# A change to a kernel

A Trainium2 kernel in raw Bass for eight cores. Each change is traced through the code before it is run; then its result is given, and at the end why.

## The inputs

From the reference program:

~~~python
D_MODEL = 1024
BATCH = 4
SEQ = 4096
DEPTH = 2
DEC_BATCH = 32
DEC_SEQ = 32
PAST_LEN = 4096
CHUNK = 64
N_MIXERS = 2
N_ATTN_LAYERS = (DEPTH + 1) // 2
N_GMLP_LAYERS = DEPTH // 2
HEAD_DIM = 64
N_HEADS = D_MODEL // HEAD_DIM
N_KV_HEADS = 4
GQA_GROUP = N_HEADS // N_KV_HEADS
WINDOW = 128
WIN_CHUNKS = WINDOW // CHUNK
QKV_DIM = (N_HEADS + 2 * N_KV_HEADS) * HEAD_DIM
GMLP_CHUNK = 128
GMLP_HALF = 3 * D_MODEL
GMLP_GROUPS = 8
GMLP_GROUP_DIM = GMLP_HALF // GMLP_GROUPS
D_FF = 4 * D_MODEL
PLE_DIM = 256
EPS = 1e-6
NEG_INF = -1e30
kernel_name = 'hybrid_swa_sink_gmlp_stream_step'
def setup_inputs(seed: int = 0) -> dict:
    key = jax.random.key(seed)
    ks = jax.random.split(key, 24)
    f32 = jnp.float32
    nrm = lambda k, shape, scale: jax.random.normal(k, shape, f32) * scale
    win_rows = min(WINDOW, PAST_LEN)
    return {
        'x_prompt': nrm(ks[0], (BATCH, SEQ, D_MODEL), 1.0),
        'x_sample': nrm(ks[1], (DEC_BATCH, DEC_SEQ, D_MODEL), 1.0),
        'p_prompt': nrm(ks[2], (DEPTH, BATCH, SEQ, PLE_DIM), 1.0),
        'p_sample': nrm(ks[3], (DEPTH, DEC_BATCH, DEC_SEQ, PLE_DIM), 1.0),
        'cache_k': nrm(ks[4], (N_ATTN_LAYERS, DEC_BATCH, win_rows, N_KV_HEADS, HEAD_DIM), 1.0),
        'cache_v': nrm(ks[5], (N_ATTN_LAYERS, DEC_BATCH, win_rows, N_KV_HEADS, HEAD_DIM), 1.0),
        'g_mix': 1.0 + nrm(ks[6], (DEPTH, D_MODEL), 0.05),
        'g_ffn': 1.0 + nrm(ks[7], (DEPTH, D_MODEL), 0.05),
        'g_ple': 1.0 + nrm(ks[8], (DEPTH, D_MODEL), 0.05),
        'attn_w_qkv': nrm(ks[9], (N_ATTN_LAYERS, D_MODEL, QKV_DIM), D_MODEL ** -0.5),
        'attn_q_norm': 1.0 + nrm(ks[10], (N_ATTN_LAYERS, HEAD_DIM), 0.05),
        'attn_k_norm': 1.0 + nrm(ks[11], (N_ATTN_LAYERS, HEAD_DIM), 0.05),
        'attn_sinks': nrm(ks[12], (N_ATTN_LAYERS, N_HEADS), 1.0),
        'attn_w_o': nrm(ks[13], (N_ATTN_LAYERS, N_HEADS * HEAD_DIM, D_MODEL), (N_HEADS * HEAD_DIM) ** -0.5),
        'gmlp_w_uv': nrm(ks[14], (N_GMLP_LAYERS, D_MODEL, 2 * GMLP_HALF), D_MODEL ** -0.5),
        'gmlp_v_norm': 1.0 + nrm(ks[15], (N_GMLP_LAYERS, GMLP_HALF), 0.05),
        'gmlp_w_s': nrm(ks[16], (N_GMLP_LAYERS, GMLP_GROUPS, GMLP_CHUNK, GMLP_CHUNK), 0.5 * GMLP_CHUNK ** -0.5),
        'gmlp_b_s': 1.0 + nrm(ks[17], (N_GMLP_LAYERS, GMLP_GROUPS, GMLP_CHUNK), 0.02),
        'gmlp_w_out': nrm(ks[18], (N_GMLP_LAYERS, GMLP_HALF, D_MODEL), GMLP_HALF ** -0.5),
        'ffn_w1': nrm(ks[19], (DEPTH, D_MODEL, D_FF), D_MODEL ** -0.5),
        'ffn_w2': nrm(ks[20], (DEPTH, D_FF, D_MODEL), D_FF ** -0.5),
        'ple_w_proj': nrm(ks[21], (DEPTH, PLE_DIM, D_MODEL), PLE_DIM ** -0.5),
        'ple_w_gate': nrm(ks[22], (DEPTH, D_MODEL, D_MODEL), D_MODEL ** -0.5),
    }
~~~

## The kernel

This version passes the check below. Parts that the changes do not touch are left out, as marked.

~~~python
from contextlib import ExitStack
import numpy as np
import concourse.bass as bass
import concourse.mybir as mybir
from concourse.bass_utils import run_bass_kernel_spmd
F32 = mybir.dt.float32
BF16 = mybir.dt.bfloat16
AF = mybir.ActivationFunctionType
ALU = mybir.AluOpType
AX = mybir.AxisListType
EPS = 1e-6
N_HEADS = 16
SLOPES = [2.0 ** (-8.0 * (h + 1) / N_HEADS) for h in range(N_HEADS)]
NEG = -32768.0
NST = 2
TPS = 8
TP = TPS * 128
TMAX = TP + 128
NTOK = NST * TP + 128
NWB = 6
SLOT = 4096
AW = 73728 // 2
CN_G = 0
CN_QK = 48
CN_QS = 50
CN_SINK = 58
CN_VG = 74
CN_N = 98
GCOL = {"n0": 0, "nh": 0, "gn": 8, "fn0": 16, "fn1": 24, "pn0": 32, "pn1": 40}
def groups_of(st):
    return [(0, 512), (512, 512)] + ([(TP, 128)] if st == NST - 1 else [])
def tiles_of(t0, n):
    return range(t0 // 128, (t0 + n) // 128)
def by_chunk(ph, gi):
    return ph in ("gn", "n0", "nh")
def pooled(ph, gi):
    return ph == "nh" or ph == "n0" and gi != 0
def norm_tail(st, ph, gi, lag=0):
    out = [[] for _ in range(lag)] + [([] if by_chunk(ph, gi) else [("nm", st, ph, gi)]) + [("rs", st, ph, gi)]]
    if not ph.startswith("fn"):
        out += [[("ap", st, ph, gi, c), ("ap", st, ph, gi, c + 1)] for c in range(0, 8, 2)]
    return out
def unslot(slots):
    return [s for slot in slots for s in slot]
def pairwise(x, y):
    n = max(len(x), len(y))
    return [(x[i] if i < len(x) else []) + (y[i] if i < len(y) else []) for i in range(n)]
def merged(*parts):
    live = [[list(p), float(t), 0.0] for p, t in parts]
    out = []
    while live:
        s = min(live, key=lambda x: x[2] / x[1])
        if not s[0]:
            live.remove(s)
            continue
        steps, cost = s[0].pop(0)
        s[2] += cost
        out += steps
    return out
def flat(bundles):
    return [s for steps, _ in bundles for s in steps]
def small(gi):
    return gi in ("h", 2)
def head_job(kind, st, gi, c):
    return (kind, st, gi, c // 4 * 4 if small(gi) else c)
def qkv_bundles(st, gi, n, halo=False):
# ... lines 67 to 90 left out
def pooled_norm(st, ph, gi):
    out = [[("psq", st, ph, gi, c)] for c in range(2)]
    out += [[("nm", st, ph, gi, c)] + ([("psq", st, ph, gi, c + 2)] if c < 6 else []) for c in range(8)]
    return out + norm_tail(st, ph, gi)
def doubled(slots):
    return [slots[i] + (slots[i + 1] if i + 1 < len(slots) else []) for i in range(0, len(slots), 2)]
def threaded(bundles, slots, first):
    out = []
    for i, (steps, cost) in enumerate(bundles):
        j = i - first
        out.append((steps + (slots[j] if 0 <= j < len(slots) else []), cost))
    return out + [(x, 512) for x in slots[max(0, len(bundles) - first):]]
def attn_bundles(st, tiles):
    units = [(t, g) for t in tiles for g in range(4)]
    out = []
    for i in range(len(units) + 3):
        if i < len(units):
            for half in range(2):
                out.append(([("sc", st) + units[i] + (half,)], 1024))
        if 2 <= i < len(units) + 2:
            out.append(([("pv", st) + units[i - 2]], 1024))
        if i >= 3 and units[i - 3][1] == 3:
            out.append(([("tr", st, units[i - 3][0])], 1024))
    return out
def sample_bundles(st):
    out = []
    for g in range(4):
        out += [([("ss", st, g, kt)], 1024) for kt in range(2)]
        if g:
            out.append(([("spv", st, g - 1)], 1300))
    out += [([], 1024), ([("spv", st, 3)], 1300), ([], 1024), ([("tr", st, TPS)], 1024)]
    return out
def wo_bundles(st, gi, n, wait=()):
    out = []
    for dc in range(8):
        out.append(([("wo", st, gi, dc, 0)], 4 * max(n, 128)))
        steps = [("wo", st, gi, dc, 1), ("cp", st, "fn0", gi, dc), ("sq", st, "fn0", gi, dc)]
        if dc == 1:
            steps += wait
        out.append((steps, 4 * max(n, 128)))
    return out, unslot(norm_tail(st, "fn0", gi))
def blocks8(kind, st, tag, ph, ng):
    seq = [(dc, gi) for dc in range(6) for gi in range(ng)] + [(dc, gi) for gi in range(ng) for dc in (6, 7)]
    out, wait = [], []
    for dc, gi in seq:
        out.append((kind, st) + tag + (dc, gi))
        out += wait
        if kind == "wx":
            out.append(("cp", st, ph, gi, dc))
        out.append(("sq", st, ph, gi, dc))
        wait = unslot(norm_tail(st, ph, gi)) if dc == 7 and gi == 0 else []
    return out, [norm_tail(st, ph, gi, gi if ng == 3 else 1) for gi in range(1, ng)]
def ffn_steps(st, l, wait):
    ng = len(groups_of(st))
    out = []
    for f in range(32):
        for gi in range(ng):
            out.append(("w1", st, l, f, gi))
            out += wait.pop(0) if wait else []
    more, tails = blocks8("w2", st, (l,), "pn%d" % l, ng)
    return out + more, tails
def ple_bundles(st, l, gi, n, wait):
    out = []
    for dc in range(8):
        steps = [("pg", st, l, gi, dc)]
        steps += wait.pop(0) if wait else []
        if l == 0 and dc >= 1:
            steps.append(("sq", st, "gn", gi, dc - 1))
        if l == 0 and dc >= 2:
            steps.append(("nm", st, "gn", gi, dc - 2))
        if dc == 7:
            steps += unslot(wait)
        out.append((steps, 10 * max(n, 128)))
    if l == 1:
        return out, []
    tail = norm_tail(st, "gn", gi)
    return out, [[("sq", st, "gn", gi, 7)], [("nm", st, "gn", gi, 6)], [("nm", st, "gn", gi, 7)] + tail[0]] + tail[1:]
def gate_bundles(st, l, tails):
    grp = groups_of(st)
    out, wait = [], tails[0]
    late = []
    if len(tails) > 1:
        wait, late = pairwise(wait, tails[1][:3]), tails[1][3:]
    for gi in range(len(grp)):
        bundles, wait = ple_bundles(st, l, gi, grp[gi][1], pairwise(wait, late) if gi == 1 else wait)
        out += [list(steps) for steps, _ in bundles]
    return out, wait
def rv_tiles(s):
    return [TPS] if s[2] == 2 else list(range(TPS))
def gmlp_steps(st, wait):
    grp = groups_of(st)
    ng = len(grp)
    out = []
    for gi in range(ng):
        for j in range(2):
            for t in tiles_of(*grp[gi]):
                out.append(("vv", st, gi, j, t))
                out += wait.pop(0) if wait else []
    order = [2, 0, 1] if ng == 3 else [0, 1]
    for j in range(2, 8):
        for gi in order:
# ... lines 192 to 207 left out
def unslot_pairs(tails):
    wait = []
    for t in tails:
        wait = pairwise(wait, t)
    return wait
def stage_order(st):
# ... lines 214 to 217 left out
    if st == 0:
        out.append(("clear", 0))
        for c in range(8):
            out += [("sq", 0, "n0", 0, c), ("nm", 0, "n0", 0, c)]
        out += unslot(norm_tail(0, "n0", 0))
        out += flat(threaded(qkv_bundles(0, 0, 512), doubled(pooled_norm(0, "nh", "h")), 9))
        out += flat(qkv_bundles(0, "h", 128, halo=True))
        rest = [(slot, 1600) for slot in pooled_norm(0, "n0", 1)]
    else:
        qkv = threaded(qkv_bundles(st, 0, 512), doubled(pooled_norm(st, "n0", 2)), 0)
        out += flat(threaded(qkv, pooled_norm(st, "n0", 1), 4))
        rest = []
# ... lines 230 to 239 left out
    else:
        out += merged((sample_bundles(st), 18000), (wo, 33000))
        wo, wait = wo_bundles(st, 2, 128, wait)
        out += flat(wo)
    steps, tails = ffn_steps(st, 0, [[], wait])
    out += steps
    gates, wait = gate_bundles(st, 0, tails)
    out += unslot(gates)
    steps, wait = gmlp_steps(st, wait)
    out += steps
    steps, tails = ffn_steps(st, 1, wait)
    out += steps
    gates, _ = gate_bundles(st, 1, tails)
    if not last:
        gates[1].append(("clear", 1))
        for c in range(8):
            gates[3 + c].append(("sq", 1, "n0", 0, c))
            gates[5 + c].append(("nm", 1, "n0", 0, c))
        for i, slot in enumerate(norm_tail(1, "n0", 0)):
            gates[(12, 13, 14, 14, 15)[i]] += slot
    return out + unslot(gates)
ORDER = [s for st in range(NST) for s in stage_order(st)]
class Count:
    def __init__(self):
        self.n = 0
        self.at = {}
    def mark(self, key):
        self.n += 1
        self.at[key] = self.n
    def __getitem__(self, key):
        return self.at[key]
WBLOCKS = []
# ... lines 272 to 281 left out
WIDX = {b: i for i, b in enumerate(WBLOCKS)}
def weights_of(s):
    k, st = s[0], s[1]
# ... lines 285 to 290 left out
    if k == "w1":
        return ["a%d%d" % (s[2], s[3] // 4)]
    if k == "w2":
        return ["b%d%d" % (s[2], s[3])]
    if k == "pg":
        return ["p%d" % s[2], "g%d%d" % (s[2], s[4] // 4)]
    if k == "vv":
        return ["v%d" % s[3]]
    if k == "uu":
        return ["u%d" % s[2]]
    if k == "wx":
        return ["x%d" % s[2]]
    return []
BANK = {}
FULL = {}
STAT = Count()
SQ = Count()
RING = {}
RINGREL = {}
PSQ = Count()
PRING = {}
SU = Count()
ACCREL = {}
RS = Count()
AP = Count()
NA = Count()
RH = Count()
AD = Count()
ADREL = {}
HID = Count()
H = Count()
PU = {}
PUREL = {}
PR = Count()
US = Count()
SSQ = Count()
RVD = Count()
RVA = Count()
GN = Count()
VG = Count()
WLAST = {}
def tabulate():
    used = [0] * 8
    filled = [0] * 8
    ring = {}
    def take(key, banks, name=None):
        name = name or tuple(banks)
        i = ring.get(name, 0)
        ring[name] = i + 1
        b = banks[i % len(banks)]
        used[b] += 1
        BANK[key] = (b, used[b])
        if key[0] not in ("rs", "hb"):
            filled[b] += 1
            FULL[key] = filled[b]
    pool = None
    pu = 0
    holder = {}
    user = {}
    nring = 0
    for s in ORDER:
        k, st = s[0], s[1]
        if k == "begin":
            pool = [0, 1, 2]
        elif k == "sq":
            SQ.mark(s)
            region = (2 if s[3] == "h" else s[3], s[2].startswith("pn"))
            if by_chunk(*s[2:4]):
                nring += 1
                RING[s] = nring
                RINGREL[nring] = ("nm",) + s[1:]
            elif s[4] == 0:
                ACCREL[s] = user.get(region)
            else:
                SU.mark(s)
                nring += 1
                RING[s] = nring
                RINGREL[nring] = s if s[4] < 7 else ("nm",) + s[1:4]
            if s[4] == 7 and region[1] and not by_chunk(*s[2:4]):
                user[region] = s
        elif k == "psq":
            PSQ.mark(s)
            PRING[PSQ.n] = ("nm",) + s[1:]
        elif k == "cp":
            NA.mark(s)
        elif k == "nm":
            bank = 5 if s[2] == "nh" else 3 if s[2] == "fn0" else 3 + s[3]
            if s[:4] == ("nm", 0, "n0", 1):
                bank = 2
            if len(s) == 4 or s[4] == 0:
                take(("rs",) + s[1:4], [bank])
            STAT.mark(s)
        elif k == "rs":
            RS.mark(s)
        elif k == "ap":
            AP.mark(s)
            user[2 if s[3] == "h" else s[3], False] = s
        elif k in ("kp", "qp"):
            if s[4] == 0:
                take(s[:4], [0, 1, 2, 6, 7] if s[2] == 0 else [0, 1] if s[2] == 2 else pool)
            else:
                hb = ("hb",) + s[:4]
                SQ.mark(hb)
                nring += 1
                RING[hb] = nring
                RINGREL[nring] = hb
        elif k == "hb":
            take(s, [3])
            STAT.mark(s)
            RH.mark(s)
            AD.mark(s)
            ADREL[AD.n] = ("job", s[1:])
        elif k == "vp":
            take(s, [0, 1, 2, 6, 7] if s[2] == 0 else [0, 1] if s[2] == 2 else pool)
        elif k == "sc":
            take(s, [4, 5] if s[2] < 4 else [4, 5, 2])
            PU[s] = (pu // 2 % 4, pu % 2)
# ... lines 408 to 410 left out
        elif k in ("pv", "spv"):
# ... lines 412 to 424 left out
        elif k == "w1":
            pool = [0, 1, 2, 6, 7]
            take(s, pool)
            AD.mark(s)
            HID.mark(s)
            ADREL[AD.n] = ("hid", s)
        elif k == "w2":
            take(s, pool)
            H.mark(s)
            user[s[4], False] = s
        elif k == "pg":
            take(s + ("p",), pool)
            take(s + ("g",), pool)
            AD.mark(s)
            H.mark(s)
            ADREL[AD.n] = ("h", s)
        elif k == "vv":
            take(s, pool)
            SSQ.mark(s)
        elif k == "rv":
            for t in rv_tiles(s):
                RVD.mark((st, t))
                if t == TPS:
                    for j in range(8):
# ... lines 449 to 464 left out
UKEY = {n: s[1:] for s, n in US.at.items()}
def build_program():
    nc = bass.Bass("TRN2", target_bir_lowering=False)
    def din(name, shape):
        return nc.dram_tensor(name, list(shape), F32, kind="ExternalInput").ap()
    def dout(name, shape):
        return nc.dram_tensor(name, list(shape), F32, kind="ExternalOutput").ap()
# ... lines 472 to 502 left out
    def sem(name):
        return es.enter_context(nc.semaphore(name))
    def sb(name, shape, dt):
        return es.enter_context(nc.sbuf_tensor(name, list(shape), dt))
    hT = sb("hT", [128, 8, TMAX], F32)
    nT = sb("nT", [128, 8, TMAX], BF16)
# ... lines 509 to 512 left out
    tph = [tp[:, 256 * i:256 * i + 256].bitcast(BF16) for i in range(2)]
    rs_t = sb("rstd", [128, TMAX], F32)
    bias4 = sb("bias4", [128, 6, 128], BF16)
    WtT = sb("WtT", [128, 2, 8, 128], BF16)
    bbc = sb("bbc", [128, 1024], F32)
    cnt = sb("cn_t", [128, CN_N], F32)
    gq = sb("gq", [128, 8], F32)
    esink = sb("esink", [128, 16], F32)
# ... lines 521 to 527 left out
    rcs = [sb(f"rcs{i}", [128, 4], F32) for i in range(3)]
    ssq_t = sb("ssq", [128, 72], F32)
    rsv_t = sb("rsv", [128, 9], F32)
    wring = [sb(f"wr{i}", [128, SLOT], BF16) for i in range(NWB)]
    arena = sb("arena", [128, AW], BF16)
    pb = [es.enter_context(nc.psum_tensor(f"pb{i}", [128, 512], F32)) for i in range(8)]
    def carve(lo, shape, dt):
        n = int(np.prod(shape))
        if dt == F32:
            ap = arena[:, lo // 2:lo // 2 + 2 * n].bitcast(F32)
            assert lo + 4 * n <= 2 * AW
        else:
            ap = arena[:, lo // 2:lo // 2 + n]
            assert lo + 2 * n <= 2 * AW
        if len(shape) == 2:
            ap = ap.rearrange("p (a b) -> p a b", a=shape[0])
        elif len(shape) == 3:
            ap = ap.rearrange("p (a b c) -> p a b c", a=shape[0], b=shape[1])
        return ap
    qT = carve(0, [8, TMAX], BF16)
    kz = carve(18432, [4, TMAX], BF16)
# ... lines 549 to 556 left out
    stg = [carve(54912 + 1024 * i, [256], F32) for i in range(2)]
    wsf = carve(57344, [2, 8, 128], F32)
    trl = carve(65536, [128], F32)
    xp = carve(57344, [8, 512], F32)
    pz = [carve(57344 + 4352 * i, [2176], BF16) for i in range(2)]
    hid = carve(0, [32, TMAX], BF16)
    SLB = 9 * 384 * 2
    gvn = [carve((j + 1) * SLB, [9, 384], BF16) for j in range(8)]
    prd = [carve(g * SLB, [3, TMAX], BF16) for g in range(8)]
    gvall = carve(SLB, [8, 9 * 384], BF16)
    uring = [carve(9 * SLB + i * 1024, [512], BF16) for i in range(8)]
    vgr = [carve(9 * SLB + 8192 + i * 1536, [384], F32) for i in range(2)]
    vgr += [a[:, 0:384] for a in adr] + [rs_t[:, 384 * i:384 * i + 384] for i in range(3)]
    full = [sem(f"full{b}") for b in range(8)]
    ev = [sem(f"evicted{b}") for b in range(8)]
    stat = sem("stat_mm")
    sqs = sem("square")
    psqs = sem("pool_square")
    sus = sem("square_summed")
    rss = sem("rstd_set")
    aps = sem("norm_applied")
    nas = sem("h_copied")
    rhs_ = sem("head_rstd")
    hids = sem("hidden")
    hs = sem("h_added")
    rcsem = sem("softmax_rc")
    ssqs = sem("v_squares")
    rvd = sem("v_sum")
    rva = sem("v_rstd")
    gns = sem("v_normed")
    prs = sem("product")
    inis = sem("dve_setup")
    pinis = sem("pool_setup")
    esk = sem("exp_sink")
    setup2 = sem("spatial_weights")
    halos = sem("halo_kept")
    kfs = sem("k_f32")
    vgs = sem("gv_out")
    nvst = sem("v_staged")
    pzs = sem("sample_cleared")
    kvi = sem("kv_cleared")
    wl = [sem(f"w_loaded{i}") for i in range(NWB)]
    xl = [[sem(f"x_loaded{gi}_{c}") for c in range(8)] for gi in range(3)]
# ... lines 600 to 611 left out
    N_INI = 9
    def span_all(st):
        return TP + (128 if st == NST - 1 else 0)
    P_LOADS = {(0, 0): 16, (0, 1): 32, (1, 0): 48, (1, 1): 64}
    def xcount(st, gi):
        return 16 * (st + 1) if gi < 2 else 16
    def wslot(name, st):
        i = WIDX[name, st]
        return i % NWB, 16 * (i // NWB + 1)
    def wview(name, st, a, b):
        return wring[WIDX[name, st] % NWB][:, 0:a * b].rearrange("p (c f) -> p c f", c=a)
    def hview(s, c):
        _, st, ph, gi = s[:4]
        t0, n = (0, 128) if gi == "h" else groups_of(st)[gi]
        if ph == "nh":
            return hTh[:, c, :]
        if ph == "n0" and st == 1 and gi == 0:
            return xp[:, c, :]
        return hT[:, c, t0:t0 + n]
    def rsview(ph, gi, t0, n):
        return rs_t[:, TP:TP + 128] if ph == "nh" else rs_t[:, t0:t0 + n]
    def accview(st, ph, gi):
        if ph.startswith("pn"):
            return adr[gi][:] if gi < 2 else acc2
        t0, n = (TP, 128) if gi == "h" else groups_of(st)[gi]
        return rs_t[:, t0:t0 + n]
    def span(st, gi):
        return (0, 128) if gi == "h" else groups_of(st)[gi]
    def kjob(st, t, g):
        if t < 0:
            return head_job("kp", 0, "h", g // 2)
        return head_job("kp", st, gi_of(st, t), g // 2)
    def vjob(st, t):
        if t < 0:
            return ("vp", 0, "h", 0)
        return ("vp", st, next(i for i, x in enumerate(groups_of(st)) if t in tiles_of(*x)), t)
    def head_cols(job):
        kind, st, gi, _ = job
        return (256 if kind == "kp" else 512) if small(gi) else span(st, gi)[1]
    def gi_of(st, t):
        return next(i for i, x in enumerate(groups_of(st)) if t in tiles_of(*x))
    def kv_of(st, t, g):
        if t < 0:
            return khal[:, g, :], vhal[:, g, :]
        return kz[:, g, t * 128:(t + 1) * 128], va[:, t, g, :]
    def pe_program():
        pe = nc.tensor
        seen = set()
        def first(key):
            new = key not in seen
            seen.add(key)
            return new
        def weights(name, st, a, b):
            if first((name, st)):
                slot, value = wslot(name, st)
                pe.wait_ge(wl[slot], value)
            return wview(name, st, a, b)
        def bank(job):
            b, n = BANK[job]
            if n > 1:
                pe.wait_ge(ev[b], n - 1)
            return pb[b], full[b]
        def evicted(job):
            if first(("evicted", job)):
                b, n = BANK[job]
                pe.wait_ge(ev[b], n)
        def normed(st, ph, gi, c):
            if first(("ap", st, ph, gi, c)):
                pe.wait_ge(aps, AP["ap", st, ph, gi, c])
        def copied(st, ph, gi, c):
            if first(("cp", st, ph, gi, c)):
                pe.wait_ge(nas, NA["cp", st, ph, gi, c])
        pe.wait_ge(inis, N_INI)
        for s in ORDER:
            k, st = s[0], s[1]
            if k == "nm":
                ph, gi = s[2:4]
                n = span(st, gi)[1]
                b, use = BANK["rs", st, ph, gi]
                chunk = s[4:]
                if use > 1 and chunk in ((), (0,)):
                    pe.wait_ge(ev[b], use - 1)
                sq = ("sq", st, ph, gi) + (chunk or (7,))
                if pooled(ph, gi):
                    i = PSQ[("psq",) + sq[1:]]
                    pe.wait_ge(psqs, i)
                    x = tph[(i - 1) % 2]
                else:
                    x = sqr[(RING[sq] - 1) % 3]
                    if chunk:
                        pe.wait_ge(sqs, SQ[sq])
                    else:
                        pe.wait_ge(sus, SU[sq])
                pe.matmul(pb[b][:, 0:n], ones_d[:], x[:, 0:n], start=chunk in ((), (0,)), stop=chunk in ((), (7,))).then_inc(stat, 1)
            elif k in ("kp", "qp"):
                _, _, gi, c, half = s
                t0, n = span(st, gi)
                w = weights(weights_of(s)[0], st, 8, 512)
                if half == 0:
# ... lines 711 to 720 left out
                for i, kc in todo:
                    normed(st, "nh" if gi == "h" else "n0", gi, kc)
                    x = nTh[:, kc, :] if gi == "h" else nT[:, kc, t0:t0 + n]
                    f = f0 + 128 * i
                    ins = pe.matmul(out[:, i * n:(i + 1) * n], w[:, kc, f:f + 128], x, start=(kc == 0), stop=(kc == 7))
# ... lines 726 to 732 left out
            elif k == "vp":
# ... lines 734 to 736 left out
                for kc in range(8):
                    normed(st, "nh" if gi == "h" else "n0", gi, kc)
                    x = nTh[:, kc, :] if gi == "h" else nT[:, kc, t * 128:(t + 1) * 128]
                    ins = pe.matmul(out[:, 0:256], x, w[:, kc, 256:512], start=(kc == 0), stop=(kc == 7))
                ins.then_inc(done, 1)
# ... lines 742 to 895 left out
            elif k == "wx":
                _, _, dc, gi = s
                t0, n = span(st, gi)
                w = weights("x%d" % dc, st, 24, 128)
                out, done = bank(s)
                for f in range(24):
                    if f in (0, 21, 22, 23) and first(("prd", st, gi, f)):
                        j = f if f else 20
                        pe.wait_ge(prs, PR["sp", st, j // 3, j % 3, gi])
                    ins = pe.matmul(out[:, 0:n], w[:, f, :], prd[f // 3][:, f % 3, t0:t0 + n], start=(f == 0), stop=(f == 23))
                ins.then_inc(done, 1)
    def act_program():
        act = nc.scalar
        def square(key, src, n):
            i = RING[key]
            if i > 3:
                user = RINGREL[i - 3]
                if user[0] == "sq":
                    act.wait_ge(sus, SU[user])
                else:
                    act.wait_ge(stat, STAT[user])
            act.activation(sqr[(i - 1) % 3][:, 0:n], src, AF.Square).then_inc(sqs, 1)
        def ad_slot(key):
            i = AD[key]
            if i > 3:
                how, of = ADREL[i - 3]
                if how == "job":
                    b, n = BANK[of]
                    act.wait_ge(ev[b], n)
                elif how == "hid":
                    act.wait_ge(hids, HID[of])
                else:
                    act.wait_ge(hs, H[of])
            return adr[(i - 1) % 3]
        act.wait_ge(cnl, 16)
        act.activation(esink[:], cnt[:, CN_SINK:CN_SINK + 16], AF.Exp).then_inc(esk, 1)
        act.wait_ge(inis, N_INI)
        for s in ORDER:
            k, st = s[0], s[1]
            if k == "sq":
                _, _, ph, gi, c = s
                t0, n = span(st, gi)
                if ph == "n0" and st == 1:
                    act.wait_ge(xpl[c], 16)
                elif ph == "n0":
                    act.wait_ge(xl[gi][c], xcount(st, gi))
                elif ph == "fn0":
                    b, use = BANK["wo", st, gi, c]
                    act.wait_ge(ev[b], use)
                elif ph == "fn1":
                    b, use = BANK["wx", st, c, gi]
                    act.wait_ge(ev[b], use)
                elif ph == "gn":
                    act.wait_ge(hs, H["pg", st, 0, gi, c])
                else:
                    act.wait_ge(hs, H["w2", st, int(ph[2]), c, gi])
                if c == 0 and not by_chunk(ph, gi):
                    if ph == "fn1" and st == NST - 1:
                        act.wait_ge(gst, 128)
                    if ph.startswith("pn"):
                        act.wait_ge(hids, HID["w1", st, int(ph[2]), 31, len(groups_of(st)) - 1])
                    user = ACCREL[s]
                    if user and user[0] == "ap":
                        act.wait_ge(aps, AP[user])
                    elif user and user[0] == "w2":
                        act.wait_ge(hs, H[user])
                    elif user:
                        act.wait_ge(sus, SU[user])
                    act.activation(accview(st, ph, gi), hview(s, c), AF.Square).then_inc(sqs, 1)
                else:
                    square(s, hview(s, c), n)
            elif k == "cp":
                _, _, ph, gi, c = s
                t0, n = span(st, gi)
                b, use = BANK[("wo", st, gi, c) if ph == "fn0" else ("wx", st, c, gi)]
                act.wait_ge(ev[b], use)
                g = GCOL[ph] + c
                act.activation(nT[:, c, t0:t0 + n], hT[:, c, t0:t0 + n], AF.Copy, scale=cnt[:, g:g + 1]).then_inc(nas, 1)
            elif k == "rs":
                _, _, ph, gi = s
                t0, n = span(st, gi)
                r = rsview(ph, gi, t0, n)
                b, use = BANK[s]
                act.wait_ge(stat, STAT[("nm", st, ph, gi) + ((7,) if by_chunk(ph, gi) else ())])
                act.activation(r, pb[b][:, 0:n], AF.Ln, bias=epsb[:], scale=1.0).then_inc(ev[b], 1)
                act.wait_ge(ev[b], use)
                act.activation(r, r, AF.Exp, scale=(-1.0 if ph.startswith("fn") else -0.5)).then_inc(rss, 1)
            elif k in ("kp", "qp"):
                if s[4]:
# ... lines 985 to 1004 left out
            elif k in ("sc", "ss"):
                b, use = BANK[s]
                if PUREL[s] is not None:
                    pvb, _ = BANK[PUREL[s]]
                    act.wait_ge(full[pvb], FULL[PUREL[s]])
# ... lines 1010 to 1024 left out
            elif k == "w1":
                n = span(st, s[4])[1]
                b, use = BANK[s]
                r = ad_slot(s)
                act.wait_ge(full[b], FULL[s])
                act.activation(r[:, 0:n], pb[b][:, 0:n], AF.Relu).then_inc(ev[b], 1)
            elif k == "pg":
                n = span(st, s[3])[1]
                b, _ = BANK[s + ("g",)]
                r = ad_slot(s)
                if s[3] == 0 and s[4] < 3 and (AD[s] - 1) % 3 < 2:
                    act.wait_ge(sus, SU["sq", st, "pn%d" % s[2], (AD[s] - 1) % 3, 7])
                act.wait_ge(full[b], FULL[s + ("g",)])
                act.activation(r[:, 0:n], pb[b][:, 0:n], AF.Sigmoid).then_inc(ev[b], 1)
# ... lines 1039 to 1050 left out
            elif k == "uu":
                n = span(st, s[4])[1]
                b, use = BANK[s]
                i = US[s]
                if i > 8:
                    act.wait_ge(prs, PR[("sp",) + UKEY[i - 8]])
                act.wait_ge(full[b], FULL[s])
                act.activation(uring[(i - 1) % 8][:, 0:n], pb[b][:, 0:n], AF.Gelu_apprx_tanh).then_inc(ev[b], 1)
    def dve_program():
        dve = nc.vector
        nrc = 0
        dve.memset(ones_d[:], 1.0 / 1024).then_inc(inis, 1)
        dve.memset(epsb[:], EPS).then_inc(inis, 1)
        dve.memset(blk1[:], 0.0).then_inc(inis, 1)
        dve.wait_ge(inis, 3)
        dve.memset(blk1[0:64, 0:64], 1.0 / 64).then_inc(inis, 1)
        dve.memset(blk1[64:128, 64:128], 1.0 / 64).then_inc(inis, 1)
        dve.memset(khal[:], 0.0).then_inc(inis, 1)
        dve.memset(vhal[:], 1.0).then_inc(inis, 1)
        dve.wait_ge(pinis, 2)
        dve.tensor_copy(identb[:], adr[0][:, 0:128]).then_inc(inis, 1)
        dve.wait_ge(cnl, 16)
        dve.tensor_scalar(gq[:], cnt[:, CN_QS:CN_QS + 8], cnt[:, CN_QK:CN_QK + 1], None, ALU.mult).then_inc(inis, 1)
        dve.wait_ge(inis, N_INI)
        for s in ORDER:
            k, st = s[0], s[1]
            if k == "ap":
                _, _, ph, gi, c = s
                t0, n = span(st, gi)
                dve.wait_ge(rss, RS["rs", st, ph, gi])
                o = nTh[:, c, :] if ph == "nh" else nT[:, c, t0:t0 + n]
                g = GCOL[ph] + c
                dve.scalar_tensor_tensor(o, hview(s, c), cnt[:, g:g + 1], rsview(ph, gi, t0, n), ALU.mult, ALU.mult).then_inc(aps, 1)
            elif k == "hb":
                _, kind, sj, gi, p0 = s
                t0, n = span(sj, gi)
                b, _ = BANK[s[1:]]
                r = adr[(AD[s] - 1) % 3]
                if kind == "kp" and p0 == 0 and gi == 0:
                    dve.wait_ge(kvi, 2 + 3 * sj)
                dve.wait_ge(rhs_, RH[s])
                for i in range(head_cols(s[1:]) // n):
                    p = p0 + i
                    x = pb[b][:, i * n:(i + 1) * n]
                    ri = r[:, i * n:(i + 1) * n]
                    if kind == "qp":
                        ins = dve.scalar_tensor_tensor(qT[:, p, t0:t0 + n], x, gq[:, p:p + 1], ri, ALU.mult, ALU.mult)
                        continue
                    if sj == NST - 1 and gi in (1, 2):
                        which, off = (1, 0) if gi == 2 else (0, n - 128)
                        dve.scalar_tensor_tensor(kf32[:, which, p, :], x[:, off:off + 128], cnt[:, CN_QK + 1:CN_QK + 2], ri[:, off:off + 128], ALU.mult, ALU.mult).then_inc(kfs, 1)
                    for half in range(2):
                        lo, hi = 64 * half, 64 * half + 64
                        g = 2 * p + half
                        o = khal[lo:hi, g, :] if gi == "h" else kz[lo:hi, g, t0:t0 + n]
                        ins = dve.scalar_tensor_tensor(o, x[lo:hi, :], cnt[lo:hi, CN_QK + 1:CN_QK + 2], ri[lo:hi, :], ALU.mult, ALU.mult)
                ins.then_inc(ev[b], 1)
            elif k in ("pv", "spv"):
# ... lines 1109 to 1119 left out
                dve.wait_ge(rcsem, 2 * nrc + 2)
                dve.tensor_tensor(ot[:, g * 256:(g + 1) * 256].rearrange("p (h d) -> p h d", h=4), o3[:, :, 0:64], rc[:].unsqueeze(2).to_broadcast([128, 4, 64]), ALU.mult).then_inc(ev[b], 1)
                nrc += 1
            elif k == "tr":
# ... lines 1124 to 1127 left out
            elif k == "halo":
# ... lines 1129 to 1132 left out
                for i in range(2):
                    dve.tensor_tensor(WtT[:, i, :, :], wsf[:, i, :, :], trl.unsqueeze(1).to_broadcast([128, 8, 128]), ALU.mult).then_inc(setup2, 1)
            elif k == "wx" or k == "wo" and s[4]:
                gi, dc = (s[2], s[3]) if k == "wo" else (s[3], s[2])
                t0, n = span(st, gi)
                job = s[:4]
                b, use = BANK[job]
                dve.wait_ge(full[b], FULL[job])
                dve.tensor_tensor(hT[:, dc, t0:t0 + n], pb[b][:, 0:n], hT[:, dc, t0:t0 + n], ALU.add).then_inc(ev[b], 1)
            elif k == "w1":
                _, _, l, f, gi = s
                t0, n = span(st, gi)
                b, use = BANK[s]
                r = adr[(AD[s] - 1) % 3]
# ... lines 1147 to 1152 left out
                dve.wait_ge(ev[b], use)
                dve.tensor_tensor(hid[:, f, t0:t0 + n], r[:, 0:n], r[:, 0:n], ALU.mult).then_inc(hids, 1)
            elif k == "w2":
                _, _, l, dc, gi = s
                t0, n = span(st, gi)
                b, use = BANK[s]
                dve.wait_ge(rss, RS["rs", st, "fn%d" % l, gi])
                dve.wait_ge(full[b], FULL[s])
                if H[s] > 1:
                    dve.wait_ge(hs, H[s] - 1)
                dve.tensor_tensor(tp[:, 0:n], pb[b][:, 0:n], rs_t[:, t0:t0 + n], ALU.mult).then_inc(ev[b], 1)
                dve.wait_ge(ev[b], use)
                dve.tensor_tensor(hT[:, dc, t0:t0 + n], tp[:, 0:n], hT[:, dc, t0:t0 + n], ALU.add).then_inc(hs, 1)
            elif k == "pg":
                _, _, l, gi, dc = s
                t0, n = span(st, gi)
                b, use = BANK[s + ("p",)]
                bg, useg = BANK[s + ("g",)]
                r = adr[(AD[s] - 1) % 3]
                dve.wait_ge(ev[bg], useg)
                dve.tensor_tensor(r[:, 0:n], pb[b][:, 0:n], r[:, 0:n], ALU.mult).then_inc(ev[b], 1)
                dve.wait_ge(ev[b], use)
                dve.tensor_tensor(hT[:, dc, t0:t0 + n], hT[:, dc, t0:t0 + n], r[:, 0:n], ALU.add).then_inc(hs, 1)
            elif k == "vv":
                _, _, gi, j, t = s
                b, use = BANK[s]
                if SSQ[s] > 2:
                    dve.wait_ge(ssqs, SSQ[s] - 2)
                dve.wait_ge(ev[b], use)
                x = gvn[j][:, t, :]
                dve.scalar_tensor_tensor(tph[SSQ[s] % 2][:, 0:384], x, 1.0, x, ALU.mult, ALU.mult, accum_out=ssq_t[:, t * 8 + j:t * 8 + j + 1]).then_inc(ssqs, 1)
            elif k == "rv":
                tl = rv_tiles(s)
                for t in tl:
                    dve.wait_ge(ssqs, SSQ["vv", st, gi_of(st, t), 7, t])
                    dve.reduce_sum(rsv_t[:, t:t + 1], ssq_t[:, t * 8:(t + 1) * 8], axis=AX.X).then_inc(rvd, 1)
                dve.wait_ge(rva, RVA[s + ("exp",)])
                for t in tl:
                    if t == TPS:
                        dve.wait_ge(vgl, 128)
                        for j in range(8):
                            dve.scalar_tensor_tensor(vgr[j], gvn[j][:, t, :], rsv_t[:, t:t + 1], vgr[j], ALU.mult, ALU.mult).then_inc(vgs, 1)
                        dve.wait_ge(vgs, 8)
                    v = gvall[:, :, t * 384:(t + 1) * 384]
                    dve.tensor_scalar(v, v, rsv_t[:, t:t + 1], None, ALU.mult).then_inc(gns, 1)
            elif k == "sp":
                _, _, g, j, gi = s
                t0, n = span(st, gi)
                cc = 3 * g + j
                b, use = BANK[s]
                if PR[s] > 2:
                    dve.wait_ge(prs, PR[s] - 2)
                dve.wait_ge(full[b], FULL[s])
                sg = tph[PR[s] % 2]
                i = 32 if gi == 2 else 128
                x = pb[b][:, 0:n].rearrange("p (t i) -> p t i", i=i)
                bias = bbc[:, g * 128:g * 128 + i].unsqueeze(1).to_broadcast([128, n // i, i])
                dve.scalar_tensor_tensor(sg[:, 0:n].rearrange("p (t i) -> p t i", i=i), x, cnt[:, CN_VG + cc:CN_VG + cc + 1], bias, ALU.mult, ALU.add).then_inc(ev[b], 1)
                dve.wait_ge(ev[b], use)
                ub, un = BANK[("uu",) + s[1:]]
                dve.wait_ge(ev[ub], un)
                u = uring[(US[("uu",) + s[1:]] - 1) % 8]
                dve.tensor_tensor(prd[g][:, j, t0:t0 + n], u[:, 0:n], sg[:, 0:n], ALU.mult).then_inc(prs, 1)
    def pool_program():
        pool = nc.gpsimd
# ... lines 1218 to 1227 left out
        def load_p(st, l):
            n = span_all(st)
            pool.dma_start(out=pT[:, :, 0:n], in_=pTd[l, :, :, st * TP:st * TP + n]).then_inc(pl, 16)
# ... lines 1231 to 1248 left out
        pool.dma_start(out=bias4[:], in_=cbias).then_inc(bl, 16)
        after = {("psq", 0, "n0", 1, 7): [3, 4, 5]}
        for i in range(NWB, len(WBLOCKS)):
            job = WLAST[WBLOCKS[i - NWB]]
            job = job[:-1] if job[0] == "pg" else job
            if WBLOCKS[i] in (("wo0", 1), ("wo1", 1), ("a00", 1)):
                job = ("psq", 1, "n0", 1, 7)
            after.setdefault(job, []).append(i)
        for s in ORDER:
            if s[0] == "clear":
                st = s[1]
                if st:
                    for gi in range(2):
                        b, _ = BANK["w2", st - 1, 1, 7, gi]
                        pool.wait_ge(full[b], FULL["w2", st - 1, 1, 7, gi])
                pool.memset(kz, 0.0).then_inc(kvi, 1)
                pool.memset(va[:, :, :, 64:65], 1.0).then_inc(kvi, 1)
                if st == NST - 1:
                    pool.memset(vca[:, :, :, 64:65], 1.0).then_inc(kvi, 1)
            elif s == ("tr", NST - 1, 0):
                load_p(1, 0)
                pool.wait_ge(hs, H["w2", 0, 1, 7, 1])
                pool.dma_start(out=kcz, in_=ckz.rearrange("p b g k -> p b (g k)")).then_inc(kcl, 16)
                pool.wait_ge(kvi, 5)
                for b4 in range(4):
                    pool.dma_start(out=vca[:, b4, :, 0:64], in_=cvv[:, b4, :, :]).then_inc(kcl, 16)
                pool.wait_ge(aps, AP["ap", NST - 1, "n0", 0, 7])
                for i in range(2):
                    pool.memset(pz[i], 0.0).then_inc(pzs, 1)
            elif s[0] == "psq":
                _, st, ph, gi, c = s
                n = span(st, gi)[1]
                i = PSQ[s]
                if i > 2:
                    pool.wait_ge(stat, STAT[PRING[i - 2]])
                if ph == "nh":
                    pool.wait_ge(hhl, 16)
                else:
                    pool.wait_ge(xl[gi][c], xcount(st, gi))
                pool.tensor_tensor(tph[(i - 1) % 2][:, 0:n], hview(s, c), hview(s, c), ALU.mult).then_inc(psqs, 1)
            if s[0] == "sq" and s[4] > 0 and not by_chunk(*s[2:4]):
                _, st, ph, gi, c = s
                n = span(st, gi)[1]
                x = sqr[(RING[s] - 1) % 3][:, 0:n]
                pool.wait_ge(sqs, SQ[s])
                if c > 1:
                    pool.wait_ge(sus, SU["sq", st, ph, gi, c - 1])
                pool.tensor_tensor(x if c == 7 else accview(st, ph, gi), accview(st, ph, gi), x, ALU.add).then_inc(sus, 1)
            job = s[:4] if s[0] in ("qp", "wo") and s[4] else s
            for i in after.pop(job, []):
                load_block(i)
                if i == NWB - 1:
                    load_p(0, 0)
        assert not after
    def sp_program():
        sp = nc.sync
        def load_x(st, gi, c):
            t0, n = groups_of(1)[gi]
            sp.dma_start(out=hT[:, c, t0:t0 + n], in_=xT[:, c, st * TP + t0:st * TP + t0 + n]).then_inc(xl[gi][c], 16)
        sp.dma_start(out=cnt[:], in_=cn).then_inc(cnl, 16)
        for c in range(8):
            load_x(0, 0, c)
# ... lines 1311 to 1324 left out
        for s in ORDER:
# ... lines 1326 to 1337 left out
            elif k == "vv" and s == ("vv", NST - 1, 0, 2, 0):
                sp.wait_ge(aps, AP["ap", st, "gn", 2, 7])
                for j in range(8):
                    sp.dma_start(out=vgr[j], in_=vgd[j * 384:(j + 1) * 384].partition_broadcast(128)).then_inc(vgl, 16)
            elif k == "w2" and s == ("w2", 0, 1, 7, 1):
                sp.wait_ge(hs, H[s])
                for c in range(8):
                    sp.dma_start(out=xp[:, c, :], in_=xT[:, c, TP:TP + 512]).then_inc(xpl[c], 16)
            elif k == "pg" and s[2] == 1:
                _, _, _, gi, dc = s
                t0, n = span(st, gi)
                sp.wait_ge(hs, H[s])
                sp.dma_start(out=yT[:, dc, st * TP + t0:st * TP + t0 + n], in_=hT[:, dc, t0:t0 + n]).then_inc(ys[gi][dc] if gi < 2 else ys2, 16)
                if st == 0 and dc >= 2:
                    for c in range(dc - 2, dc - 1 if dc < 7 else 8):
                        sp.wait_ge(ys[gi][c], 16)
                        load_x(1, gi, c)
        for gi in range(2):
# ... lines 1356 to 1382 left out
_PROG = {}
def make_in_maps(inp, n_cores):
# ... lines 1385 to 1389 left out
    def kblocks(w, cols):
        k, n = w.shape
        return np.ascontiguousarray(w.reshape(k // 128, 128, n // cols, cols).transpose(2, 1, 0, 3))
# ... lines 1393 to 1403 left out
    qk = np.stack([np.tile(f(inp["attn_q_norm"])[0], 2), np.tile(f(inp["attn_k_norm"])[0], 2)], 1)
# ... lines 1405 to 1463 left out
def kernel(**inputs):
    n_cores = 8
    if "p" not in _PROG:
        _PROG["p"] = build_program()
    nc = _PROG["p"]
    in_maps = make_in_maps(inputs, n_cores)
    res = run_bass_kernel_spmd(nc, in_maps, core_ids=list(range(n_cores)))
    return assemble(res.results, n_cores)
~~~

## The check

Each version is built for the chip and then run in the instruction-level simulator with its race detector on. The run must end, and the outputs must be finite and agree with the reference within bounds. A version can fail by a data race, a semaphore race, a deadlock, NaN or inf, wrong values, a read of memory that it has not written, or a refusal by the build. The simulator fills memory that was never written with NaN and refuses most reads of bytes that still belong to an earlier tile.

## Change 1, to the kernel above

~~~diff
--- before.py
+++ after.py
@@ -35,6 +35,8 @@
     return ph in ("gn", "n0", "nh")
 def pooled(ph, gi):
     return ph == "nh" or ph == "n0" and gi != 0
+def gate_norm(s):
+    return s[2].startswith("pn") and s[3] > 0
 def norm_tail(st, ph, gi, lag=0):
     out = [[] for _ in range(lag)] + [([] if by_chunk(ph, gi) else [("nm", st, ph, gi)]) + [("rs", st, ph, gi)]]
     if not ph.startswith("fn"):
@@ -313,6 +315,7 @@
 ACCREL = {}
 RS = Count()
 AP = Count()
+APG = Count()
 NA = Count()
 RH = Count()
 AD = Count()
@@ -383,7 +386,7 @@
         elif k == "rs":
             RS.mark(s)
         elif k == "ap":
-            AP.mark(s)
+            (APG if gate_norm(s) else AP).mark(s)
             user[2 if s[3] == "h" else s[3], False] = s
         elif k in ("kp", "qp"):
             if s[4] == 0:
@@ -575,6 +578,7 @@
     sus = sem("square_summed")
     rss = sem("rstd_set")
     aps = sem("norm_applied")
+    apg = sem("gate_norm_applied")
     nas = sem("h_copied")
     rhs_ = sem("head_rstd")
     hids = sem("hidden")
@@ -676,8 +680,12 @@
                 b, n = BANK[job]
                 pe.wait_ge(ev[b], n)
         def normed(st, ph, gi, c):
-            if first(("ap", st, ph, gi, c)):
-                pe.wait_ge(aps, AP["ap", st, ph, gi, c])
+            s = ("ap", st, ph, gi, c)
+            if first(s):
+                if gate_norm(s):
+                    pe.wait_ge(apg, APG[s])
+                else:
+                    pe.wait_ge(aps, AP[s])
         def copied(st, ph, gi, c):
             if first(("cp", st, ph, gi, c)):
                 pe.wait_ge(nas, NA["cp", st, ph, gi, c])
@@ -955,7 +963,9 @@
                     if ph.startswith("pn"):
                         act.wait_ge(hids, HID["w1", st, int(ph[2]), 31, len(groups_of(st)) - 1])
                     user = ACCREL[s]
-                    if user and user[0] == "ap":
+                    if user and user[0] == "ap" and gate_norm(user):
+                        act.wait_ge(apg, APG[user])
+                    elif user and user[0] == "ap":
                         act.wait_ge(aps, AP[user])
                     elif user and user[0] == "w2":
                         act.wait_ge(hs, H[user])
@@ -1074,7 +1084,7 @@
         dve.wait_ge(inis, N_INI)
         for s in ORDER:
             k, st = s[0], s[1]
-            if k == "ap":
+            if k == "ap" and not gate_norm(s):
                 _, _, ph, gi, c = s
                 t0, n = span(st, gi)
                 dve.wait_ge(rss, RS["rs", st, ph, gi])
@@ -1275,6 +1285,13 @@
                 pool.wait_ge(aps, AP["ap", NST - 1, "n0", 0, 7])
                 for i in range(2):
                     pool.memset(pz[i], 0.0).then_inc(pzs, 1)
+            elif s[0] == "ap" and gate_norm(s):
+                _, st, ph, gi, c = s
+                t0, n = span(st, gi)
+                g = GCOL[ph] + c
+                pool.wait_ge(rss, RS["rs", st, ph, gi])
+                pool.wait_ge(hs, H["w2", st, int(ph[2]), 7, gi])
+                pool.scalar_tensor_tensor(nT[:, c, t0:t0 + n], hT[:, c, t0:t0 + n], cnt[:, g:g + 1], rs_t[:, t0:t0 + n], ALU.mult, ALU.mult).then_inc(apg, 1)
             elif s[0] == "psq":
                 _, st, ph, gi, c = s
                 n = span(st, gi)[1]
~~~

### Trace

1. The hunks in order.
   - `gate_norm(s)` is new: true when `s[2]` starts with "pn" and `s[3] > 0`.
   - `APG = Count()` is a second counter.
   - In `tabulate`, an "ap" step marks APG or AP; the `user` entry is unchanged.
   - `apg` is a new semaphore.
   - `normed` on TensorE waits on `apg` or `aps`.
   - The accumulator guard in the "sq" branch of `act_program` picks `apg` or `aps`.
   - `dve_program` skips gated "ap" steps.
   - `pool_program` gains a branch that waits on `rss` and `hs`, then runs `scalar_tensor_tensor` from hT, cnt and rs_t into nT, incrementing `apg`.

2. The predicate. The key is `("ap", st, ph, gi, c)`, so `s[2]` is the phase and `s[3]` the group. The group "h" occurs only with "nh", where `startswith("pn")` is false and the comparison with 0 is not reached. For stage 0, layers 0 and 1 gate gi = 1: 8 + 8 = 16 steps. For stage 1, gi = 1 and 2: 32 more. Final `apg` is 48.

3. Do the counts agree with the increments? AP is marked exactly when the step is not gated, and VectorE executes it under `k == "ap" and not gate_norm(s)`. APG is marked on the complement, executed under `s[0] == "ap" and gate_norm(s)`. Both engines walk ORDER, so the nth mark is the nth increment. The printed aps waits on VectorE's products name "n0" chunk 7 and "gn" group 2 chunk 7, both still in AP. Lines of the PE, SP and Pool programs are left out; nothing is assumed of them.

4. Is the branch reachable in the Pool if-chain? It follows `elif s == ("tr", NST - 1, 0)` and precedes `elif s[0] == "psq"`. No earlier test matches an "ap" tuple. The later `if s[0] == "sq"` and the `after` lookup still run. An "ap" tuple is not "qp" or "wo", so the lookup key is `s` itself.

5. Operand legality. hT and rs_t are fp32 SBUF, cnt[:, g:g+1] is a [128,1] fp32 SBUF scalar, nT is bf16 SBUF. `hT[:, c, t0:t0 + n]` gives 128 partitions by 512 or 128 elements, as do rs_t and nT. No PSUM is touched, which is the hard ban for GpSimd in the Trainium skill's PSUM page. For pn0, g = 32 + c; for pn1, 40 + c; the last is 47, below CN_QK = 48. Whether the builder takes this particular opcode on GpSimd is not stated by the Trainium skill; the engine takes two-input elementwise work (`tensor_tensor` here), and the form stays a residual risk.

6. Read of hT. Who writes it last? The VectorE "w2" step: `dve.tensor_tensor(hT[:, dc, t0:t0 + n], tp...).then_inc(hs, 1)`. `blocks8` puts dc 0..5 first, then dc 6, 7 per group, so H["w2", st, l, 7, gi] exceeds the value of every other dc of that group. Each w2 also waits `hs >= H[s] - 1`. The new `pool.wait_ge(hs, H["w2", st, int(ph[2]), 7, gi])` therefore covers chunks 0..7. `int("pn1"[2])` is 1, the right layer.

7. Read of rs_t and cnt. ACT writes rs_t by Ln, then Exp with `.then_inc(rss, 1)`; the Pool waits for RS of the same ("rs", st, ph, gi). For "pn", `rsview` gives `rs_t[:, t0:t0 + n]`, the same slice that the Pool reads. cnt arrives by a DMA on cnl; VectorE waited `dve.wait_ge(cnl, 16)` before any hs increment, so the hs wait carries it.

8. Write of nT: may an earlier reader still be busy? The earlier readers are the w1 matmuls of the same layer. The awaited w2 step waited `full[b]` of a matmul issued after all w1 matmuls. The TensorE page states that matmuls start and complete in program order, so they are done. The ACT "cp" writes preceded those reads by `copied`'s `nas` wait.

9. Does the next writer of hT overrun the Pool's reads? The "pg" step adds into hT on VectorE, formerly behind "ap" on the same queue. It now does `dve.wait_ge(ev[bg], useg)`; ACT's Sigmoid raised that after `act.wait_ge(full[b], FULL[s + ("g",)])`. The gate matmul contracts 1024 = 8 chunks of the normed h. Its lines are left out; if it obtains its input by `normed`, as the changed helper implies, chunk 7 of `apg` precedes the first add for that group. During pg gi = 0 VectorE writes columns 0..511, while the Pool reads 512..1023 or 1024..1151: disjoint.

10. Does the next writer of rs_t overrun? For layer 0 it is ("rs", st, "gn", gi), reached after "gn" squares that wait hs of pg of that group, hence after step 9's chain. For layer 1 of stage 0, group 1 next gets the "n0" rstd of stage 1; its `stat` follows Pool "psq" steps on x that SP loads after `ys`, itself after pg's hs. The gv tiles in rs_t[0:1152] are loaded after `aps` of "gn" group 2 chunk 7, whose group-1 and group-2 gates precede it. For layer 0, VectorE's next nT write, "gn", waits on rss behind those same gates.

11. The ACT guard. ACCREL holds `user[region]` for regions (gi, False). Before fn0 the last entry is an "n0" ap, before fn1 a "gn" ap, both non-gated; pn's own region is (gi, True), holding only "sq". So the `apg` arm hardly matters, but is correct.

12. Could the Pool stall in a cycle? Trip gi = 1, stage 0: tail is `[], [nm, rs], [ap0, ap1], ... [ap6, ap7]`, spread over pg gi = 0, dc 0..5. The Pool's waits at ap0 are on rs and w2 dc 7, earlier in ORDER. The rs needs nm on PE, which needs `sus` from the Pool's own sum at sq 7, earlier still. With three groups, gi = 2 has lag 2 and is merged by `pairwise`; its apfs come before pg gi = 2. Correction of that word: its ap steps. Weight loads sit behind ap steps on the Pool queue, yet those ap steps need only earlier entries. `load_block` is left out, so its waits are not judged.

13. Semaphore order. `rss` is raised only by ACT, `apg` only by Pool, `hs` only by VectorE, each on one queue that the PSUM page calls strict FIFO. The GpSimd page warns that Pool instructions are no barrier between Q7 cores; here no ap reads what a preceding Pool instruction wrote (sqr or tph), and each core writes its own partitions. PE waits for each chunk's own value, and the increment fires when all eight cores are done. Could apg 2 arrive before 1? The instructions are popped in order by every core, so the slowest core finishes 1 before 2.

14. Shared port contention with VectorE only delays either engine, by the SBUF page; no value changes. The arithmetic, dtype and operands are those of the removed VectorE instruction.

15. No fault follows from the printed lines. The riskiest new access is the Pool's read of hT, which VectorE's "pg" add later overwrites; `dve.wait_ge(ev[bg], useg)` behind the gate matmul's `normed` closes it, and the hs wait closes the other side. What remains is acceptance of the opcode on GpSimd and the unprinted pg branch. A pass is forecast.

Verdict before the run: it passes the check (chance of passing: 82 in 100).

### Result

The version was refused by the build.

~~~text
ValueError: I-442: Engine Pool is invalid for TensorScalarPtr instruction. Must be DVE. A scalar_tensor_tensor runs only on the Vector engine (DVE), and the compiler refuses the program. Use nc.vector.scalar_tensor_tensor
  line 1484, in kernel: _PROG["p"] = build_program()
  line 1379, in build_program: pool_program()
  line 1294, in pool_program: pool.scalar_tensor_tensor(nT[:, c, t0:t0 + n], hT[:, c, t0:t0 + n], cnt[:, g:g + 1], rs_t[:, t0:t0 + n], ALU.mult, ALU.mult).then_inc(apg, 1)
~~~

## Trying a fix

The build refuses `scalar_tensor_tensor` on Pool with I-442: its TensorScalarPtr instruction must be on DVE. The added `pool.scalar_tensor_tensor(nT[...], hT[...], cnt[:, g:g + 1], rs_t[...])` is the only such call printed for Pool; step 5 left its acceptance open. A repair that keeps the step on Pool has to form h times rstd times gain there with an opcode it takes. `pool.tensor_tensor` already runs there, so two of them serve, the second taking the gain column through `to_broadcast`; a `tensor_scalar` with a pointer could meet the same refusal. The second reads nT from the first, so it must wait for the first's completion. `apg` then rises twice per step, and marking APG twice makes every existing `APG[...]` name the second increment.

~~~diff
--- before.py
+++ after.py
@@ -388,4 +388,6 @@
         elif k == "ap":
             (APG if gate_norm(s) else AP).mark(s)
+            if gate_norm(s):
+                APG.mark(s)
             user[2 if s[3] == "h" else s[3], False] = s
         elif k in ("kp", "qp"):
@@ -1292,5 +1294,8 @@
                 pool.wait_ge(rss, RS["rs", st, ph, gi])
                 pool.wait_ge(hs, H["w2", st, int(ph[2]), 7, gi])
-                pool.scalar_tensor_tensor(nT[:, c, t0:t0 + n], hT[:, c, t0:t0 + n], cnt[:, g:g + 1], rs_t[:, t0:t0 + n], ALU.mult, ALU.mult).then_inc(apg, 1)
+                o = nT[:, c, t0:t0 + n]
+                pool.tensor_tensor(o, hT[:, c, t0:t0 + n], rs_t[:, t0:t0 + n], ALU.mult).then_inc(apg, 1)
+                pool.wait_ge(apg, APG[s] - 1)
+                pool.tensor_tensor(o, o, cnt[:, g:g + 1].to_broadcast([128, n]), ALU.mult).then_inc(apg, 1)
             elif s[0] == "psq":
                 _, st, ph, gi, c = s
~~~

Both instructions use an opcode already present on Pool, and the wait for `APG[s] - 1` orders the in-place product. TensorE waits for the even count, so it never reads the half-finished nT; `apg` ends at 96. The product is now rounded to bf16 twice, a small error before the gate's sigmoid. Remaining risks are the broadcast operand on Pool and the left-out pg branch, which likely reads nT behind `normed`. A pass is likely. Chance of passing: 83 in 100.

The patched version passed the check.

The run confirms that Pool takes two `tensor_tensor` products, the second with the gain column broadcast; the patched version was not run on a chip. The patch cures the fault and keeps the gated steps on Pool. It gives up the single rounding of the removed form, and adds an instruction and a wait. No run tested the double mark or that wait alone. The forecast's `normed` in the pg branch is a guess at left-out lines.

## Why change 1 failed

The deciding rule comes from the message: the engine is checked per instruction while `pool_program()` is being built, and this form belongs to the Vector engine alone. Operand shapes, semaphore counts and order play no part. Before the change all `scalar_tensor_tensor` calls printed are `dve.` calls, so the printed lines met the rule.

On a chip. The build refuses this version, so no program exists and nothing reaches a chip.

The trace in hindsight. Step 5 reached the deciding question and left it open. It wrote that "the engine takes two-input elementwise work (`tensor_tensor` here), and the form stays a residual risk"; that `tensor_tensor` is accepted is no evidence for another instruction. Step 15 named the same doubt, called the read of hT "the riskiest new access" and forecast a pass; that ranking and that forecast were wrong. The printed code gave a warning: the printed Pool compute of the passing kernel is only `memset` and `tensor_tensor`. No printed line states the prohibition itself; knowing the build's engine rule decides the case.

One other slip is minor: step 13 lists the Pool's earlier writes as "sqr or tph", but the Pool also accumulates into `accview`, which for the "fn" phases is a slice of `rs_t`. Its conclusion holds for the refused version, since ACT writes `rs_t` again before the `rss` count that the "ap" step awaits. In the patched version the second product does read what the Pool has just written, and its wait on `apg` orders the two.

The refusal came before any run of the failing version. The patched version ran with the same `hs` and `rss` waits and passed, which agrees with the ordering arguments of steps 6 to 12 without testing each alone. The counts in step 2, 16 and 32 giving 48 gated steps, hold; in the patched version each step raises `apg` twice.

To carry over. When a change moves an instruction to another engine, check that this very instruction is allowed there, not merely a similar one; `scalar_tensor_tensor` is refused on the Pool engine though `tensor_tensor` is accepted.
